# A change to a kernel

A Trainium2 kernel in raw Bass. Each change is traced through the code before it is run; then its result is given, and at the end why.

## The inputs

From the reference program:

~~~python
D_MODEL = 1024
BATCH = 1
SEQ = 512
DEPTH = 1
DEC_BATCH = 8
DEC_SEQ = 1
PAST_LEN = 1024
PAGE_SIZE = 128
N_META = 16
N_HEADS = 8
HEAD_DIM = 64
ATTN_WIDTH = N_HEADS * HEAD_DIM
N_IDX_HEADS = 8
IDX_DIM = 64
TOPK_MAX = 256
N_BUCKETS = 32
MAX_DISTANCE = 128
POOL_WINDOWS = (2, 4, 8, 16)
POOL_GROUPS = 4
POOL_WIDTH = D_MODEL // 2
POOL_GROUP_DIM = POOL_WIDTH // POOL_GROUPS
POOL_STATE = 15
N_EXPERTS = 32
TOP_EXPERTS = 4
D_EXPERT = D_MODEL
SWIGLU_LIMIT = 7.0
SWIGLU_ALPHA = 1.702
MOE_BLOCK = 64
Q_BLOCK = 128
EPS = 1e-6
SEG_WIDTHS = (ATTN_WIDTH, ATTN_WIDTH, ATTN_WIDTH, N_IDX_HEADS * IDX_DIM, IDX_DIM, N_IDX_HEADS, POOL_WIDTH, D_MODEL, D_MODEL)
IN_WIDTH = sum(SEG_WIDTHS)
kernel_name = 'dsa_pool_moe_hybrid_step'
_drawn_inputs = setup_inputs
def setup_inputs(seed: int = 0) -> dict:
    key = jax.random.key(seed)
    ks = jax.random.split(key, 24)
    f32 = jnp.float32
    n_pages = PAST_LEN // PAGE_SIZE
    n_used = DEC_BATCH * n_pages
    n_pool = n_used + n_used // 4
    def nrm(k, shape, scale):
        return jax.random.normal(k, shape, f32) * scale
    return {
        'x_prompt': nrm(ks[0], (BATCH, SEQ, D_MODEL), 1.0),
        'x_sample': nrm(ks[1], (DEC_BATCH, DEC_SEQ, D_MODEL), 1.0),
        'cache_k': nrm(ks[2], (DEPTH, n_pool, PAGE_SIZE, N_HEADS, HEAD_DIM), 1.0),
        'cache_v': nrm(ks[3], (DEPTH, n_pool, PAGE_SIZE, N_HEADS, HEAD_DIM), 1.0),
        'cache_kidx': nrm(ks[4], (DEPTH, n_pool, PAGE_SIZE, IDX_DIM), 1.0),
        'state_pool': nrm(ks[5], (DEPTH, DEC_BATCH, POOL_STATE, POOL_WIDTH), 1.0),
        'page_table': jax.random.permutation(ks[6], n_pool)[:n_used].reshape(DEC_BATCH, n_pages).astype(jnp.int32),
        'meta_tokens': nrm(ks[7], (N_META, D_MODEL), 1.0),
        'rel_bias': nrm(ks[8], (N_BUCKETS, N_HEADS), 0.5),
        'g_mix': 1.0 + nrm(ks[9], (DEPTH, D_MODEL), 0.05),
        'w_in': nrm(ks[10], (DEPTH, D_MODEL, IN_WIDTH), D_MODEL ** -0.5),
        'w_pool_mix': nrm(ks[11], (DEPTH, POOL_GROUPS, POOL_GROUP_DIM, POOL_GROUP_DIM), POOL_GROUP_DIM ** -0.5),
        'pool_scale': 1.0 + nrm(ks[12], (DEPTH, POOL_WIDTH), 0.05),
        'w_br_attn': nrm(ks[13], (DEPTH, ATTN_WIDTH, D_MODEL), ATTN_WIDTH ** -0.5),
        'w_br_pool': nrm(ks[14], (DEPTH, POOL_WIDTH, D_MODEL), POOL_WIDTH ** -0.5),
        'w_out': nrm(ks[15], (DEPTH, D_MODEL, D_MODEL), D_MODEL ** -0.5),
        'g_ffn': 1.0 + nrm(ks[16], (DEPTH, D_MODEL), 0.05),
        'w_router': nrm(ks[17], (DEPTH, D_MODEL, N_EXPERTS), D_MODEL ** -0.5),
        'b_router': nrm(ks[18], (DEPTH, N_EXPERTS), 0.01),
        'w_gate_up': nrm(ks[19], (DEPTH, N_EXPERTS, D_MODEL, 2 * D_EXPERT), D_MODEL ** -0.5),
        'b_gate_up': nrm(ks[20], (DEPTH, N_EXPERTS, 2 * D_EXPERT), 0.01),
        'w_down': nrm(ks[21], (DEPTH, N_EXPERTS, D_EXPERT, D_MODEL), D_EXPERT ** -0.5),
        'b_down': nrm(ks[22], (DEPTH, N_EXPERTS, D_MODEL), 0.01),
        'g_final': 1.0 + nrm(ks[23], (D_MODEL,), 0.05),
    }
def setup_inputs(seed=0):
    import zlib
    import numpy as np
    out = dict(_drawn_inputs(seed))
    spreads = {}
    factors = {'b_gate_up': 8.0, 'b_down': 8.0}
    for name, (base, spread) in spreads.items():
        noise = np.random.default_rng([zlib.crc32(name.encode()), seed]).standard_normal(out[name].shape)
        drawn = base * np.exp(spread * noise) if base else spread * noise
        out[name] = jnp.asarray(drawn.astype(out[name].dtype))
    for name, factor in factors.items():
        out[name] = (out[name] * factor).astype(out[name].dtype)
    return out
~~~

## The kernel

This version passes the check below. Parts that the changes do not touch are left out, as marked.

~~~python
from contextlib import ExitStack
import concourse.bass as bass
import numpy as np
from concourse import mybir
F32 = mybir.dt.float32
BF16 = mybir.dt.bfloat16
I32 = mybir.dt.int32
U32 = mybir.dt.uint32
ALU = mybir.AluOpType
ACT = mybir.ActivationFunctionType
AX = mybir.AxisListType
POOL = mybir.EngineType.Pool
SP = mybir.EngineType.SP
P = 128
D = 1024
KD = D // P
META, SEQ, NS = 16, 512, 8
NP_ = META + SEQ
NT = NP_ + NS
HALF = NT // 2
NQ = NT - META
HQ = NQ // 2
NTILE = 5
TAIL = NT - 4 * P
QT = SEQ // P
H, HD = 8, 64
AW = H * HD
PAGE, NPAGE, NPOOL = 128, 8, 80
PAST = PAGE * NPAGE
KEYS_S = PAST + 1
TOPK_P = min(256, SEQ // 4)
TOPK_S = min(256, KEYS_S // 4)
NB = 32
PG = 4
NE, TOPE = 32, 4
CAP = 96
SLOTS = 128
GRP = 32
PASSES = -(-NQ // CAP)
SELS = NE + 1
ROUNDS = 3
SEG = 512
STRIP = 640
OUT = -1.0e30
NONCAUSAL = -3.0e38
TAKEN = -3.3e38
EPS = 1e-6
PAD = 16
RING = 4096
KEYS = [META + P * (t + 1) for t in range(QT)]
TROWS = [P, P, P, P, NS]
SCORE_AT = {3: 0, 2: 528, 1: 928, 0: 1200}
SCORE_W = 1344
C_ID, C_TRI, C_IOTA, C_EXP, C_TOK, C_TRASH, C_RCNT, C_WSEL, C_VALID, C_SELG, C_G32, C_SELM, C_H8, C_W = \
    0, 128, 256, 352, 384, 389, 390, 454, 462, 463, 527, 655, 659, 667
def build_step(nc, xT, xnat, consts, g_mix, w_mt, w_v, w_mix, pool_scale, w_bra, w_brp, w_out,
# ... lines 57 to 60 left out
    with ctx:
        def sb(name, shape, dt=F32):
            return ctx.enter_context(nc.sbuf_tensor(name, shape, dt))
        def sem(name):
            return ctx.enter_context(nc.semaphore(name))
        def dram(name, shape, dt=F32):
            return nc.dram_tensor(name, shape, dt).ap()
# ... lines 68 to 70 left out
        W6 = sb("weight_ring", [P, 6 * RING])
        X1 = sb("region_x1", [P, KD * NT])
        X2 = sb("region_x2", [P, KD * NT])
        KI = sb("region_ki", [P, NT])
        WR = sb("region_w", [P, 4 * 1024])
# ... lines 76 to 92 left out
        with ExitStack() as early:
            HR, QK, QI, VN = [early.enter_context(nc.sbuf_tensor(name, [P, n], F32)) for name, n in
                              (("region_h", KD * NT), ("region_qk", 8 * NT), ("region_qi", 4 * NT), ("region_v", NTILE * AW))]
        XR = sb("region_experts", [P, 2176 + 7 * SEG + KD * CAP])
# ... lines 97 to 102 left out
        def rows_of(t):
            return slice(META + P * t, META + P * t + TROWS[t])
        def part(region, at, *shape):
            n = int(np.prod(shape))
            v = region[:, at:at + n]
            names = "abcd"[:len(shape)]
            if len(shape) == 1:
                return v
            return v.rearrange(f"p ({' '.join(names)}) -> p {' '.join(names)}", **dict(zip(names[1:], shape[1:])))
        def slot(n):
            return n * RING
        ident = cst[:, C_ID:C_ID + P]
# ... lines 115 to 147 left out
        pt_m = [part(W6, slot(2) + 2048 + P * n, P) for n in range(2)]
# ... lines 149 to 153 left out
        lg2 = [part(W6, slot(5) + 1056 * n, 1056) for n in range(2)]
# ... lines 155 to 172 left out
        def xn(t):
            return part(QK, D * t, D) if t < 4 else part(VN, 0, D)
        def hf(t):
            return part(X2, D * t, D) if t < 4 else part(VN, D, D)
# ... lines 177 to 207 left out
        def small(at, n=1):
            return smalls[:, at:at + n]
# ... lines 210 to 217 left out
        rsum = small(149, 40)
        rms = small(189, 5)
        rms2 = small(194, 5)
        eps_t = small(200)
        sum4 = small(201, 5)
        gcol = [small(206 + n) for n in range(2)]
        spare = small(208)
        unused = [small(209 + n) for n in range(2)]
        top_v = part(WR, 3936, NTILE, 8)
        top_i = part(WR, 3976, NTILE, 8).bitcast(U32)
        PS = ctx.enter_context(nc.psum_tensor("PS", [P, 8, 512], F32))
        PSF = PS[:, :, :].rearrange("p a b -> p (a b)")
        def bank(n, w=512, at=0):
            return PSF[:, 512 * n + at:512 * n + at + w]
        PB = [PS[:, 0:2, :], PS[:, 2:4, :]]
        GB = [PS[:, 2 * n:2 * n + 2, :] for n in range(4)]
        AB = [PSF[:, 4 * 512:6 * 512], PSF[:, 6 * 512:8 * 512]]
        SB_ = [PSF[:, 0:1024], PSF[:, 6 * 512:8 * 512]]
        PTB = [bank(2), bank(3)]
        RX = bank(1)
        SS = PS[:, 4:6, :]
        PTM = [bank(5, P)] + [bank(7, P, P)] * (QT - 1)
        L_g = [bank(4, 256), bank(5, 256)]
        L_n = [bank(6, 1)[0:32], bank(7, 1)[0:32]]
        O_g = [bank(5), bank(6)]
        AO = [bank(4), bank(5)]
        names = """Lqk_done acc_done acc_init actT_ready act_full act_taken all_added ao_scaled ao_taken
        as_ready attn_s_done b_mult b_rows_in b_wide_done bd_in bias_in biased causal_done clamp_done
        cmp_ready cnt_ready cst_in dots_ready down_done dve_step dve_taken eps_set exp_done exps_done fin_gb
        fin_rs fin_sq fin_y back_ready gT_done gT_turned g_ready gate_picked gated gb_ready gcol_set gmix_in gx_ready
        hTe_ready h_done hfT_ready hfT_taken hf_done idx_kept idx_ready kidx_in kinew_set kvu late_in lgp_done lgs_done
        log_taken m_done m_ready mask_done mb_done mb_ready mq_done mxT_ready nmax_s og_ready om_done ones_set
        out_done po_step pool_done  pool_pad proj_done psT_ready ps_norm pt_ready ptm_taken pt_taken ptz_done
        pv_pair rank_ready relu_done rms_set round_done router_ready row_ms rsumT_ready rsum_set s_ready
        sel_ready sidx_taken sig_done slot5_set slot_ready slots_moved small_in smask_done sq_done sq_sum
        ss_ready stT_in strip_in sums_ready may turned unused_done up_full vm_in v_parts vnew_in vtail_out wblk_done
        wcol_in wiT_in wi_out wo0_in wo1_in wv_in xg_done xn_in xt_ready y_ready y_rest zero_late zero_rows zi_set
        zq_done zq_zero ztmp_in""".split()
        S = {n: sem(n) for n in names}
        w_full = [sem(f"w_full{n}") for n in range(4)]
        kv_full = [sem(f"kv_full{n}") for n in range(2)]
        r_full = [sem(f"ring_full{n}") for n in range(7)]
        gath = [sem(f"gathered{n}") for n in range(2)]
# ... lines 261 to 263 left out
        J_QI, J_KI, J_WI, J_K, J_Q, J_P, J_V, J_MIX, J_GATE = 0, 4, 5, 6, 10, 14, 18, 23, 27
        zq_v = zq[:, 0:1032].rearrange("p (c x) -> p c x", x=258)
        J_A, J_WO = 51, 59
        RANK = 1 + 2 * ((J_WO + 1) % 2)
        N_MT = 17
        ITEMS = N_MT + 3 * KD + KD
        def job_of(n):
            if n < 5:
                return J_QI + n
            if n < N_MT:
                return J_K + n - 5
            return J_GATE + n - N_MT if n < N_MT + 3 * KD else J_A + n - N_MT - 3 * KD
        DOTS = [(t, h) for t in (3, 2, 1, 0) for h in range(H)]
        ORDER = (3, 0, 1, 2)
        WO_ORDER = (0, 1, 2, 4, 3)
        HEADS = [(t, h) for t in ORDER for h in range(H)]
        def link(eng, ins, name, count):
            count[0] += 1
            ins.then_inc(S[name], 1)
            eng.wait_ge(S[name], count[0])
        block = ctx.enter_context(nc.Block())
        @block.sync
        def _(sp):
            def item(n):
                if n >= 4:
                    sp.wait_ge(S["proj_done"], job_of(n - 4) + 1)
                if n < N_MT:
                    src, w = w_mt[n], 1024
                elif n < N_MT + 3 * KD:
                    d, k = divmod(n - N_MT, 3)
                    src, w = ((w_mt[N_MT + 2 * d], 1024), (w_brp[d], 512), (w_mt[N_MT + 2 * d + 1], 1024))[k]
                else:
                    src, w = w_bra[n - N_MT - 3 * KD], 512
                sp.dma_start(wring[:, n % 4, 0:w], src).then_inc(w_full[n % 4], 16)
            def pages(n):
                if n >= 2:
                    sp.wait_ge(S["kvu"], n - 1)
                cache = cache_kT if n < NS else cache_v
                b = n % NS
                _, found = nc.values_load_multi_w_load_instructions(pt_sb[0:1, NPAGE * b:NPAGE * b + NPAGE], [SP], min_val=0, max_val=NPOOL - 1)
                for j, page in enumerate(found):
                    sp.dma_start(kv[n % 2][:, j, :], cache[bass.ds(page, 1)].rearrange("a p x -> (a p) x")).then_inc(kv_full[n % 2], 16)
# ... lines 306 to 327 left out
            for n in range(9, 12):
                item(n)
            sp.wait_ge(S["dots_ready"], len(DOTS))
            sp.wait_ge(S["zi_set"], 16 * 16)
            sp.dma_start(o_state, state[:, 1:, :]).then_inc(S["out_done"], 16)
            pages(0)
            pages(1)
            for n in range(12, N_MT):
                item(n)
            sp.wait_ge(S["dots_ready"], len(DOTS) + 1)
            sp.dma_start(bias_sb, bias_s).then_inc(S["bias_in"], 16)
            for n in range(2, NS + 2):
# ... lines 340 to 361 left out
            def ring_load(c, e):
                if c < 4:
                    src = w_gu[bass.ds(e, 1), c].rearrange("a p x -> (a p) x")
                else:
                    src = w_down[bass.ds(e, 1), c - 4].rearrange("a p x -> (a p) x")
                sp.dma_start(W6[:, slot(c):slot(c + 1)], src).then_inc(r_full[c], 16)
            def second_load(e, u):
                src = w_gu[bass.ds(e, 1), 1].rearrange("a p x -> (a p) x")
                sp.dma_start(W7[:, :] if u else W6[:, slot(1):slot(2)], src).then_inc(r_full[6 if u else 1], 16)
            def bias_load(e):
                sp.dma_start(b_rows[0:P:GRP, :], b_gu[bass.ds(e, 1)].rearrange("a j x -> (a j) x")).then_inc(S["b_rows_in"], 16)
            sp.wait_ge(S["kvu"], 2 * NS)
            sp.dma_start(wo[0], w_out[0]).then_inc(S["wo0_in"], 16)
            sp.dma_start(wo[1], w_out[1]).then_inc(S["wo1_in"], 16)
            sp.wait_ge(S["ao_scaled"], QT + 1)
            for n in range(N_MT + 4 + 3 * KD, ITEMS):
                item(n)
# ... lines 379 to 413 left out
            def experts(b, first):
                with sp.Fori(first, NE // 2) as i:
                    for u in range(2):
                        load(b, i * 2 + u, u)
# ... lines 418 to 435 left out
        def _(po):
# ... lines 437 to 473 left out
            def diagonal(t):
                return score[:, SCORE_AT[t] + META + P * t:SCORE_AT[t] + KEYS[t]]
# ... lines 476 to 509 left out
            def add_mask(i):
                t, h = HEADS[i]
                w = KEYS[t]
                back = 512 - META - P * t
                po.tensor_tensor(mb[i % 2][:, 0:w], score[:, SCORE_AT[t]:SCORE_AT[t] + w], strip[:, h, back:back + w], ALU.add)\
                    .then_inc(S["mb_done"], 1)
                po.wait_ge(S["mb_done"], i + 1)
            for d in range(KD):
                if d == KD - 1:
                    po.wait_ge(S["og_ready"], 2)
                    po.wait_ge(S["mask_done"], QT)
                    link(po, po.affine_select(out=diagonal(0), in_=diagonal(0), compare_op=ALU.is_ge, fill=OUT, base=0,
                                              pattern=[[-1, P]], channel_multiplier=1), "po_step", n)
# ... lines 523 to 541 left out
            def gather(b, e, u):
                po.wait_ge(S["idx_ready"], b * SELS + e + 1)
                po.sem_inc(S["may"], 1)
                po.indirect_dma_start(xg[u][:, :], None, h_rows, bass.IndirectOffsetOnAxis(ap=idx_i[u][:, :], axis=0),
                                      bounds_check=NQ - 1, oob_is_err=False)\
                    .then_inc(gath[u], 16)
# ... lines 548 to 562 left out
            def experts(b, first=False):
                gather(b, 0, 0)
                with po.Fori(0, NE // 2 - 1 if first else NE // 2) as i:
                    pair(b, i, first)
                if not first:
                    po.wait_ge(scat[1], (b * (NE // 2) + NE // 2) * 16)
            def last_pair():
                pair(0, NE // 2 - 1, True, True)
# ... lines 571 to 581 left out
        def _(act):
            def take(j, dst, src, func=ACT.Copy, scale=1.0):
                act.wait_ge(S["proj_done"], j + 1)
                return nc.scalar.activation(dst, src, func, scale=scale)
            def wide(j):
                return PB[j % 2][:, :, 0:HALF]
            def wide_q(j):
                return PB[j % 2][:, :, 0:HQ]
            def halves(ap):
                return ap.rearrange("p (a b) -> p a b", a=2)
# ... lines 592 to 601 left out
            act.activation(halves(kiT[0:64]), wide(J_KI)[0:64], ACT.Copy)
            act.activation(halves(kiT[64:P]), wide(J_KI)[0:64], ACT.Copy).then_inc(S["act_taken"], 1)
            act.wait_ge(S["proj_done"], J_WI + 1)
            nc.scalar.activation(wi_nat[:, 0:4, :], PB[J_WI % 2][:, 0, 0:32].rearrange("p (t h) -> p t h", h=H), ACT.Copy)
            nc.scalar.activation(wi_nat[0:NS, 4, :], PB[J_WI % 2][0:NS, 0, 32:40], ACT.Copy).then_inc(S["act_taken"], 1)
            for i, (t, h) in enumerate(DOTS):
                act.wait_ge(S["dots_ready"], i + 1)
                if i >= 2:
                    act.wait_ge(S["acc_done"], i - 1)
                act.activation(relu_p[i % 2][:, 0:KEYS[t]], AB[i % 2][:, 0:KEYS[t]], ACT.Relu)\
                    .then_inc(S["relu_done"], 1)
                if i % 8 == 1 and i > 8:
                    c = i // 8 - 1
                    take(J_K + c, halves(kT[:, c, :]), wide(J_K + c)).then_inc(S["act_taken"], 1)
            take(J_K + 3, halves(kT[:, 3, :]), wide(J_K + 3)).then_inc(S["act_taken"], 1)
            act.wait_ge(S["dots_ready"], len(DOTS) + 1)
            act.activation(relu_s, PSF[:, 4 * 512:4 * 512 + KEYS_S], ACT.Relu).then_inc(S["relu_done"], 1)
            for c in range(4):
# ... lines 620 to 622 left out
            for hp in range(2):
                for g in range(2):
                    act.activation(zq_v[64 * hp:64 * hp + 64, :, 128 * g + hp:128 * g + hp + 121:40],
                                   qT[64 * hp:64 * hp + 64, :, NP_ + 4 * g:NP_ + 4 * g + 4], ACT.Copy).then_inc(S["zq_done"], 1)
            act.wait_ge(S["pool_pad"], 1)
            for g in range(PG):
# ... lines 629 to 632 left out
            for q in range(3):
                act.activation(vN[0:TAIL, 4, P * q:P * q + P], PB[(J_V + 4) % 2][32 * q:32 * q + TAIL, 0, 0:P], ACT.Copy)
            act.activation(vN[0:TAIL, 4, 3 * P:AW], PB[(J_V + 4) % 2][96:96 + TAIL, 0, 0:P], ACT.Copy).then_inc(S["act_taken"], 1)
            for g in range(PG):
                act.wait_ge(S["small_in"], 80)
                take(J_MIX + g, halves(pT[:, g, PAD + META:]), wide_q(J_MIX + g), scale=psc_sb[:, g:g + 1]).then_inc(S["act_taken"], 1)
            act.wait_ge(S["acc_done"], len(DOTS))
            act.wait_ge(S["sidx_taken"], 1)
            act.wait_ge(S["pool_done"], PG)
            for d in range(KD):
                j = J_GATE + 3 * d
                take(j, halves(sbb[:, d, META:NT]), wide_q(j), ACT.Sigmoid).then_inc(S["act_taken"], 1)
                if d == 0:
                    act.wait_ge(S["out_done"], 16 * 4)
                else:
                    act.wait_ge(S["b_mult"], d)
                act.wait_ge(S["proj_done"], j + 2)
                nc.scalar.activation(halves(btmp[:, META:NT]), wide_q(j + 1), ACT.Copy).then_inc(S["act_taken"], 1)
                take(j + 2, halves(sga[:, d, META:NT]), wide_q(j + 2), ACT.Sigmoid).then_inc(S["act_taken"], 1)
                if d == 0:
                    act.wait_ge(S["nmax_s"], 1)
                    for g in range(2):
                        act.activation(lg_s[:, g, :], lg_s[:, g, :], ACT.Exp, bias=nmx2[:, g:g + 1], accum_out=es2[:, g:g + 1])\
                            .then_inc(S["exps_done"], 1)
            def pt_out(i):
                t = HEADS[i][0]
                act.wait_ge(S["pt_ready"], i + 1)
                if i >= 4:
                    act.wait_ge(S["pv_pair"], i // 2 - 1)
                full = (t + 1) * P
                act.activation(pt[i % 4][:, 0:full], PTB[i % 2][:, 0:full], ACT.Copy).then_inc(S["pt_taken"], 1)
                if i % H == H - 1:
                    n = i // H
                    if n >= 2:
                        act.wait_ge(S["pv_pair"], 4 * n - 4)
                    act.activation(pt_m[n % 2], PTM[n], ACT.Copy).then_inc(S["ptm_taken"], 1)
            def ao_out(n):
                act.wait_ge(S["pv_pair"], 4 * n + 4)
                act.activation(attnT[:, :, rows_of(ORDER[n])], AO[n % 2].rearrange("p (c r) -> p c r", c=4), ACT.Copy)\
                    .then_inc(S["ao_taken"], 1)
            for i, (t, h) in enumerate(HEADS):
                w = KEYS[t]
                act.wait_ge(S["lgp_done"], i + 1)
                act.activation(lg[i % 4][:, 0:w], lg[i % 4][:, 0:w], ACT.Exp, bias=nmax[:, i:i + 1], scale=-1.0,
                               accum_out=esum[:, i:i + 1]).then_inc(S["exp_done"], 1)
                if i >= 2:
                    pt_out(i - 2)
                if h == 3 and i > H:
                    ao_out(i // H - 1)
            pt_out(len(HEADS) - 2)
            pt_out(len(HEADS) - 1)
            ao_out(QT - 1)
            def hfT_out(n):
                r = TROWS[WO_ORDER[n]]
                act.wait_ge(S["hfT_ready"], n + 1)
                if n >= 2:
                    act.wait_ge(S["router_ready"], n - 1)
                act.activation(hfT[n % 2][:, :, 0:r], PSF[:, 3072:3072 + KD * r].rearrange("p (k r) -> p k r", k=KD),
                               ACT.Copy).then_inc(S["hfT_taken"], 1)
            for n, t in enumerate(WO_ORDER):
                r = TROWS[t]
# ... lines 694 to 705 left out
            def hTe_out(n):
                act.wait_ge(S["xt_ready"], n)
                act.activation(hTe[0].rearrange("p (a k) s -> p a (k s)", a=2), PS[:, 5:7, 0:4 * CAP], ACT.Copy).then_inc(S["hTe_ready"], 1)
            tA = bank(7).rearrange("p (k s) -> p k s", k=4)
            def pair(b, i, first=False, last=False):
                for u in range(2):
# ... lines 712 to 715 left out
                    act.wait_ge(S["turned"], ne * 2 + 1)
                    act.activation(actT[:, 0:4, :], tA[:, :, 0:CAP], ACT.Copy)
                    act.activation(actT[:, 4:8, 64:CAP], tA[:, :, CAP:SLOTS], ACT.Copy).then_inc(S["actT_ready"], 1)
                    act.wait_ge(S["clamp_done"], ne * 2 + 2)
                    act.activation(sg_t[1][0:64], gate_t[1][0:64], ACT.Sigmoid, scale=1.702).then_inc(S["sig_done"], 1)
                    if last and u == 1:
                        act.activation(warm, eps_t, ACT.Sqrt)
                    act.wait_ge(S["turned"], ne * 2 + 2)
                    act.activation(actT[:, 4:8, 0:64], tA[:, :, 0:64], ACT.Copy).then_inc(S["actT_ready"], 1)
                    if last and u == 1:
                        act.wait_ge(S["down_done"], ne * 2 + 2)
                        act.activation(y_last[0:CAP, 0:512], bank(3)[0:CAP], ACT.Copy)
                        act.activation(y_last[0:64, 768:D], bank(4, 256)[64:SLOTS], ACT.Copy).then_inc(S["y_ready"], 1)
                        continue
                    act.wait_ge(scat[u], (b * (NE // 2) + i + (1 if u == 0 or first else 0)) * 16)
# ... lines 731 to 733 left out
                    act.activation(ysc[u][0:64, 512:768], bank(4, 256)[0:64], ACT.Copy)
                    act.activation(ysc[u][0:64, 768:D], bank(4, 256)[64:SLOTS], ACT.Copy).then_inc(S["y_ready"], 1)
            def experts(b, first=False):
                hTe_out(b + 1)
                with act.Fori(0, NE // 2 - 1 if first else NE // 2) as i:
                    pair(b, i, first)
            def last_pair():
                pair(0, NE // 2 - 1, True, True)
# ... lines 742 to 757 left out
        def _(pe):
            used = [0]
            def free(j):
                if j < 2:
                    return
                if j - 2 < J_A:
                    pe.wait_ge(S["act_taken"], j - 1)
                else:
                    pe.wait_ge(S["dve_taken"], j - 1 - J_A)
            def project(j, lhs, rhs, nk, item=True, width=HALF):
                free(j)
                if item:
                    n = used[0]
                    pe.wait_ge(w_full[n % 4], 16 * (n // 4 + 1))
                for a in range(2):
                    for k in range(nk):
                        mm = pe.matmul(PB[j % 2][:, a, 0:width], lhs(k), rhs(k)[:, width * a:width * a + width],
                                       start=(k == 0), stop=(k == nk - 1))
                mm.then_inc(S["proj_done"], 1)
                used[0] += item
            def w(k):
                return wring[:, used[0] % 4, P * k:P * k + P]
            def hk(k):
                return hT[:, k, :]
            def xq(k):
                return xw[:, k, META:NT]
            def hq(k):
                return hT[:, k, META:NT]
# ... lines 786 to 809 left out
            def key_part(c, e):
                j, n = J_K + c, used[0] + c
                if e == 0:
                    free(j)
                    pe.wait_ge(w_full[n % 4], 16 * (n // 4 + 1))
                a = e // 4
                for k in range(2 * (e % 4), 2 * (e % 4) + 2):
                    mm = pe.matmul(PB[j % 2][:, a, 0:HALF], wring[:, n % 4, P * k:P * k + P], hk(k)[:, HALF * a:HALF * a + HALF],
                                   start=(k == 0), stop=(k == KD - 1))
                if e == 7:
                    mm.then_inc(S["proj_done"], 1)
# ... lines 821 to 835 left out
            used[0] += 4
            pe.wait_ge(S["relu_done"], len(DOTS))
            pe.wait_ge(S["zi_set"], 16 * 16)
            pe.wait_ge(S["kinew_set"], 2)
# ... lines 840 to 845 left out
            project(J_Q, w, hq, KD, width=HQ)
            pe.wait_ge(S["relu_done"], len(DOTS) + 1)
            pe.wait_ge(S["wblk_done"], 1)
            for a in range(3):
# ... lines 850 to 896 left out
            def sample_max():
                pe.wait_ge(S["lgs_done"], 1)
                pe.transpose(bank(7, P)[0:2], mx2, ident).then_inc(S["mxT_ready"], 1)
            def sample_max_back():
                pe.wait_ge(S["mq_done"], 1)
                pe.transpose(bank(7, 2, P), mq4, ident[0:2, 0:2]).then_inc(S["mb_ready"], 1)
            def sample_sums():
                pe.wait_ge(S["exps_done"], 2)
                pe.matmul(bank(7, 2, 132), same32, es2, start=True, stop=True).then_inc(S["sums_ready"], 1)
            def sample_turn():
                pe.wait_ge(S["ps_norm"], 2)
                for g in range(2):
                    for u in range(2):
                        mm = pe.transpose(bank(7, P, P * (2 * g + u)), lg_s[:, g, P * u:P * u + P], ident)
                mm.then_inc(S["psT_ready"], 1)
            def pv_sample(b):
# ... lines 913 to 917 left out
                for u in range(2):
                    for j in range(4):
                        mm = pe.matmul(O_g[g][32 * j:32 * j + 32], ptz[:, 4 * (2 * g + u) + j, 32 * m:32 * m + 32], kv[n % 2][:, 2 * j + u, :],
                                       start=(m == 0 and u == 0), stop=(m == 3 and u == 1 and j > 0), skip_group_check=True)
                mm.then_inc(S["kvu"], 1)
                if m == 3:
# ... lines 924 to 926 left out
            def sample_out(g):
                pe.wait_ge(S["om_done"], g + 1)
                for c in range(4):
                    mm = pe.matmul(bank(7 - 3 * g, 4, 4 * c), om[:, g, P * c:P * c + P], selm, start=True, stop=True)
                mm.then_inc(S["as_ready"], 1)
# ... lines 932 to 946 left out
                if d == 1:
                    sample_turn()
                if 2 <= d < 6:
                    pv_sample(2 * d - 3)
                if d >= 6:
                    sample_out(d - 6)
            def logits(i):
                t, h = HEADS[i]
                if i >= 2:
                    pe.wait_ge(S["lgp_done"], i - 1)
                hp = 64 * (h % 2)
                for a in range(0, KEYS[t], 512):
                    z = min(KEYS[t], a + 512)
                    mm = pe.matmul(SB_[i % 2][:, a:z], qT[hp:hp + 64, h // 2, rows_of(t)], kT[hp:hp + 64, h // 2, a:z],
                                   start=True, stop=True)
                mm.then_inc(S["s_ready"], 1)
            def turn(i):
                t, h = HEADS[i]
                pe.wait_ge(S["exp_done"], i + 1)
                if i >= 2:
                    pe.wait_ge(S["pt_taken"], i - 1)
                if i % 2:
                    n, c = i // H, i % H // 2
                    if c == 0 and n >= 2:
                        pe.wait_ge(S["ptm_taken"], n)
                    pe.matmul(PTM[n][32 * c:32 * c + 32], lg2[i // 2 % 2][:, 0:2 * META], ident, start=True, stop=True)
                for a in range(0, (t + 1) * P, P):
                    mm = pe.transpose(PTB[i % 2][:, a:a + P], lg[i % 4][:, META + a:META + a + P], ident)
                mm.then_inc(S["pt_ready"], 1)
            def values(c, n):
                i = H * n + 2 * c
                t = ORDER[n]
                pe.wait_ge(S["pt_taken"], i + 2)
                if c == 0 and n >= 2:
                    pe.wait_ge(S["ao_taken"], n - 1)
                for a in range(t + 1):
                    for hp in range(2):
                        mm = pe.matmul(AO[n % 2][64 * hp:64 * hp + 64, c * P:c * P + P], vN[:, a, P * c + HD * hp:P * c + HD * hp + HD],
                                       pt[(i + hp) % 4][:, P * a:P * a + P], start=(c == 0 and a == 0), stop=False, skip_group_check=True)
                if c == 3:
                    pe.wait_ge(S["ptm_taken"], n + 1)
                    for k in range(4):
                        mm = pe.matmul(AO[n % 2][:, k * P:k * P + P], v_meta[:, k * P:k * P + P], pt_m[n % 2],
                                       start=False, stop=True, skip_group_check=True)
                mm.then_inc(S["pv_pair"], 1)
            pe.wait_ge(S["vm_in"], 16 * H)
            pe.wait_ge(S["act_taken"], J_A)
            logits(0)
            pe.wait_ge(S["attn_s_done"], 2)
            logits(1)
            def turn_sums(n):
                pe.wait_ge(S["rsum_set"], n + 1)
                pe.wait_ge(S["ao_scaled"], n + 1)
                for c in range(4):
                    mm = pe.transpose(RX[:, c * P:c * P + P], rsum_x[:, 2 * c:2 * c + 2, :].rearrange("p a d -> p (a d)"), ident)
                mm.then_inc(S["rsumT_ready"], 1)
            PAIRS = len(HEADS) // 2
            for m in range(1, PAIRS + 2):
                if m < PAIRS:
                    logits(2 * m)
                    logits(2 * m + 1)
                if m <= PAIRS:
                    turn(2 * m - 2)
                    turn(2 * m - 1)
                if m >= 2:
                    values((2 * m - 4) % H // 2, (2 * m - 4) // H)
                if m % 4 == 1 and m > 4:
                    turn_sums(m // 4 - 1)
            pe.wait_ge(S["ao_scaled"], QT + 1)
            pe.wait_ge(S["lgp_done"], len(HEADS))
            pe.wait_ge(S["pt_taken"], len(HEADS))
            for d in range(KD):
                project(J_A + d, w, lambda k: attnT[:, k, META:NT], 4, width=HQ)
# ... lines 1020 to 1022 left out
            def hf_turn(n):
                t = WO_ORDER[n]
                r = TROWS[t]
                if n:
                    pe.wait_ge(S["hfT_taken"], n)
                pe.wait_ge(S["hf_done"], n + 1)
                for k in range(KD):
                    mm = pe.transpose(PSF[:, 3072 + r * k:3072 + r * k + r], hf(t)[0:r, P * k:P * k + P], ident[0:r, 0:r])
                mm.then_inc(S["hfT_ready"], 1)
            def route(n):
                r = TROWS[WO_ORDER[n]]
                pe.wait_ge(S["hfT_taken"], n + 1)
                if n >= 2:
                    pe.wait_ge(S["log_taken"], n - 1)
                for k in range(KD):
                    mm = pe.matmul(bank(4 + n % 2, NE)[0:r], hfT[n % 2][:, k, 0:r], wr_sb[:, k, :], start=(k == 0), stop=(k == KD - 1))
                mm.then_inc(S["router_ready"], 1)
            def rank(n):
                t = WO_ORDER[n]
                pe.wait_ge(S["m_ready"], n + 1)
                mm = pe.matmul(bank(RANK, NE, NE * t), tri, rt_m[:, t, :], start=True, stop=(n == 0))
                if n:
                    mm = pe.matmul(bank(RANK, NE, NE * t), ones[:, :], rt_before[:, n, :], start=False, stop=True)
                return mm
            def out_half(n, a, ks):
                t = WO_ORDER[n]
                for k in ks:
                    mm = pe.matmul(PB[(J_WO + n) % 2][:, a, :], sga[:, k, rows_of(t)], wo[a][:, k, :], start=(k == 0), stop=(k == KD - 1))
                return mm
# ... lines 1052 to 1075 left out
            def pick(n, e, u):
                pe.wait_ge(S["cmp_ready"], n)
                for t in range(NTILE):
                    mm = pe.matmul(bank(6, 6, 400 + 8 * u), cmpm[u][:, t, :], gx[:, t, bass.ds(e, 1), :].rearrange("p a x -> p (a x)"),
                                   start=(t == 0), stop=(t == NTILE - 1))
                mm.then_inc(S["slot_ready"], 1)
            def pick_rows_first():
                pe.wait_ge(S["cmp_ready"], 1)
                for t in range(NTILE):
                    mm = pe.matmul(bank(6, 3, 400), cmpm[0][:, t, :], gx[:, t, 0, 0:3], start=(t == 0), stop=(t == NTILE - 1))
                mm.then_inc(S["slot_ready"], 1)
            def turn_gates():
                pe.wait_ge(S["g_ready"], 1)
                for t in range(4):
                    pe.matmul(bank(2, P, P * t)[CAP:P], rt_g[:, t, :], ident, start=True, stop=True)
                pe.matmul(bank(7, P)[CAP:P], rt_g[:, 4, :], ident, start=True, stop=True).then_inc(S["gT_turned"], 1)
            def pick_gates_first():
                pe.wait_ge(S["gx_ready"], 1)
                pe.matmul(bank(RANK, NE, NE * NTILE), ones[:, :], rt_before[:, NTILE, :], start=True, stop=True)
                for t in range(NTILE):
                    mm = pe.matmul(bank(RANK, 3, 200), cmpm[0][:, t, :], gx[:, t, 0, 3:6], start=(t == 0), stop=(t == NTILE - 1))
                mm.then_inc(S["gate_picked"], 1)
            def turn_rows_first(half):
                pe.wait_ge(gath[0], half * 16)
                for k in range(KD):
                    mm = pe.transpose(bank(5 + k // 4, CAP, CAP * (k % 4)), xg[0][0:CAP, P * k:P * k + P], ident[0:CAP, 0:CAP])
                mm.then_inc(S["xt_ready"], 1)
            def weights(c, u):
                if c == 1 and u:
                    return W7[:, :].rearrange("p (k x) -> p k x", k=KD)
                return W6[:, slot(c):slot(c + 1)].rearrange("p (k x) -> p k x", k=KD)
            w_dn = W6[:, slot(4):slot(6)].rearrange("p (k x) -> p k x", k=KD)
            def gu_round(out, u, units, ks=range(KD)):
                for k in ks:
                    for j, (c, g) in enumerate(units):
                        mm = pe.matmul(out[GRP * j:GRP * j + GRP], hTe[u][:, k, GRP * g:GRP * g + GRP], weights(c, u)[:, k, :], start=(k == 0), stop=(k == KD - 1))
                if k == KD - 1:
                    mm.then_inc(S["round_done"], 1)
            def down_wide(ks):
                for k in ks:
                    for j, (q, g) in enumerate(((0, 0), (0, 1), (0, 2), (1, 2))):
                        pe.matmul(bank(3)[GRP * j:GRP * j + GRP], actT[:, k, GRP * g:GRP * g + GRP], w_dn[:, k, 512 * q:512 * q + 512],
                                  start=(k == 0), stop=(k == KD - 1))
            def down_rest(ks):
                for k in ks:
                    for j, (q, g) in enumerate(((2, 0), (2, 1), (3, 0), (3, 1))):
                        mm = pe.matmul(bank(4, 256)[GRP * j:GRP * j + GRP], actT[:, k, GRP * g:GRP * g + GRP], w_dn[:, k, 256 * q:256 * q + 256],
                                       start=(k == 0), stop=(k == KD - 1))
                return mm
# ... lines 1125 to 1157 left out
            def experts(b, first=False):
                if first:
                    pick_rows_first()
                    turn_gates()
                else:
                    pick(b * SELS + 1, 0, 0)
                turn_rows_first(b * (NE // 2 + 1) + 1)
                if first:
                    pick_gates_first()
                    pe.wait_ge(S["zero_late"], 2)
                with pe.Fori(0, NE // 2 - 1 if first else NE // 2) as i:
                    pair(b, i, first)
            def last_pair():
                pair(0, NE // 2 - 1, True, True)
# ... lines 1172 to 1193 left out
        def _(dve):
            n = [0]
            L = lambda ins: link(dve, ins, "dve_step", n)
# ... lines 1197 to 1224 left out
            for i, (t, h) in enumerate(DOTS):
# ... lines 1226 to 1231 left out
                else:
                    dve.wait_ge(S["acc_done"], i)
                    dve.scalar_tensor_tensor(out=sc, in0=rl, scalar=wi_nat[:, t, h:h + 1], in1=sc,
                                             op0=ALU.mult, op1=ALU.add).then_inc(S["acc_done"], 1)
            dve.wait_ge(S["dots_ready"], len(DOTS) + 2)
            dve.tensor_copy(score_s[0:NS], PSF[0:NS, 4 * 512:4 * 512 + KEYS_S]).then_inc(S["sidx_taken"], 1)
            dve.wait_ge(S["sidx_taken"], 1)
            def top(sc, rows, k):
                for _ in range(k // 8):
                    L(dve.max(out=max8[0:rows], in_=sc))
                    L(dve.match_replace(out=sc, in_to_replace=max8[0:rows], in_values=sc, imm_value=TAKEN))
# ... lines 1243 to 1265 left out
            def top_tile(t):
                sc = score[:, SCORE_AT[t]:SCORE_AT[t] + KEYS[t]]
                dve.wait_ge(S["causal_done"], QT - t)
                top(sc, P, TOPK_P)
                dve.tensor_scalar(sc, sc, (NONCAUSAL + TAKEN) / 2, OUT, ALU.is_gt, ALU.mult).then_inc(S["mask_done"], 1)
# ... lines 1271 to 1276 left out
            for g in range(2):
                ins = dve.tensor_scalar(dnew[:, g, :], ident[0:32, 0:32], lg_s[0:32, g, 256:257], None, ALU.mult)
            ins.then_inc(S["ptz_done"], 1)
            dve.wait_ge(S["psT_ready"], 1)
            for m in range(4):
                ins = dve.tensor_copy(ptz[:, :, 40 * m:40 * m + 8], bank(7).rearrange("p (q x) -> p q x", x=32)[:, :, 8 * m:8 * m + 8])
            ins.then_inc(S["ptz_done"], 1)
            for t in (1, 2, 3):
                top_tile(t)
            for g in range(2):
                dve.wait_ge(S["og_ready"], g + 1)
                dve.tensor_tensor(om[:, g, :].rearrange("p (h d) -> p h d", h=H), O_g[g].rearrange("p (h d) -> p h d", h=H),
                                  head8.unsqueeze(2).broadcast_to([P, H, HD]), ALU.mult).then_inc(S["om_done"], 1)
            dve.wait_ge(S["act_taken"], J_A)
            for g in range(2):
                dve.wait_ge(S["as_ready"], g + 1)
                dve.tensor_copy(attnT[:, :, NP_ + 4 * g:NP_ + 4 * g + 4], bank(7 - 3 * g, 16).rearrange("p (c m) -> p c m", c=4))\
                    .then_inc(S["attn_s_done"], 1)
            def spread_sums(n):
                dve.wait_ge(S["exp_done"], H * n + H)
                if n:
                    dve.wait_ge(S["rsumT_ready"], n)
                L(dve.reciprocal(rsum[:, H * n:H * n + H], esum[:, H * n:H * n + H]))
                dve.tensor_copy(rsum_x, rsum[:, H * n:H * n + H].unsqueeze(2).broadcast_to([P, H, HD])).then_inc(S["rsum_set"], 1)
            def scale_out(n):
                dve.wait_ge(S["ao_taken"], n + 1)
                dve.wait_ge(S["rsumT_ready"], n + 1)
                o = attnT[:, :, rows_of(ORDER[n])]
                dve.tensor_tensor(o, RX.rearrange("p (c r) -> p c r", c=4), o, ALU.mult).then_inc(S["ao_scaled"], 1)
            dve.sem_inc(S["ao_scaled"], 1)
            for i, (t, h) in enumerate(HEADS):
                w = KEYS[t]
                dve.wait_ge(S["s_ready"], i + 1)
                dve.wait_ge(S["mb_done"], i + 1)
                if i >= 4:
                    dve.wait_ge(S["pt_ready"], i // 2 * 2 - 2)
                dve.tensor_tensor_reduce(lg[i % 4][:, 0:w], SB_[i % 2][:, 0:w], mb[i % 2][:, 0:w], -1.0, 3.0e38,
                                         ALU.add, ALU.min, nmax[:, i:i + 1]).then_inc(S["lgp_done"], 1)
                if i > H and h == 1:
                    spread_sums(i // H - 1)
                if i > H and h == 7:
                    scale_out(i // H - 1)
            spread_sums(QT - 1)
            scale_out(QT - 1)
            dve.wait_ge(S["b_mult"], KD)
            for d in range(KD):
                j = J_A + d
                dve.wait_ge(S["proj_done"], j + 1)
                m = sga[:, d, META:NT].rearrange("p (a b) -> p a b", a=2)
                dve.tensor_tensor(m, PB[j % 2][:, :, 0:HQ], m, ALU.mult).then_inc(S["dve_taken"], 1)
                dve.wait_ge(S["dve_taken"], d + 1)
                dve.tensor_tensor(sga[:, d, META:NT], sga[:, d, META:NT], sbb[:, d, META:NT], ALU.add).then_inc(S["m_done"], 1)
            def norm_rows(n):
                t = WO_ORDER[n]
                r = TROWS[t]
                dve.wait_ge(S["row_ms"], 2 * n + 2)
                L(dve.reciprocal(rms[0:r, t:t + 1], rms[0:r, t:t + 1]))
                dve.scalar_tensor_tensor(out=hf(t)[0:r], in0=xn(t)[0:r], scalar=rms[0:r, t:t + 1], in1=gffn[0:r],
                                         op0=ALU.mult, op1=ALU.mult).then_inc(S["hf_done"], 1)
            def find(n):
                t = WO_ORDER[n]
                r = TROWS[t]
                dve.wait_ge(S["router_ready"], n + 1)
                dve.tensor_tensor(rt_log[0:r, t, :], bank(4 + n % 2, NE)[0:r], rt_br[0:r], ALU.add).then_inc(S["log_taken"], 1)
# ... lines 1341 to 1344 left out
                L(dve.tensor_tensor(rt_eq[:, t], iota_e.unsqueeze(1).broadcast_to([P, TOPE, NE]),
                                    rt_e[:, t, 0:TOPE].unsqueeze(2).broadcast_to([P, TOPE, NE]), ALU.is_equal))
                ins = dve.tensor_reduce(rt_m[:, t, :], rt_eq[:, t].rearrange("p k e -> p e k"), AX.X, ALU.add)
                if t == 4:
                    L(ins)
                    ins = dve.tensor_tensor(rt_m[:, 4, :], rt_m[:, 4, :], valid.broadcast_to([P, NE]), ALU.mult)
                ins.then_inc(S["m_ready"], 1)
                dve.wait_ge(S["m_ready"], n + 1)
            def add_before(n):
                m = rt_m[:, WO_ORDER[n], :]
                if n == 0:
                    L(dve.tensor_copy(rt_before[:, 1, :], m))
                else:
                    L(dve.tensor_tensor(rt_before[:, n + 1, :], rt_before[:, n, :], m, ALU.add))
# ... lines 1359 to 1425 left out
            def last_rows():
                L(dve.scalar_tensor_tensor(out=idx_t[0:CAP], in0=iota_e[0:CAP, 0:NTILE], scalar=-float(P),
                                           in1=idx_f[0:CAP].broadcast_to([CAP, NTILE]), op0=ALU.mult, op1=ALU.add))
                dve.tensor_tensor(back[0:CAP], iota_row[0:CAP].unsqueeze(1).broadcast_to([CAP, NTILE, P]),
                                  idx_t[0:CAP].unsqueeze(2).broadcast_to([CAP, NTILE, P]), ALU.is_equal).then_inc(S["back_ready"], 1)
            def compare(e, u):
                dve.tensor_tensor(cmpm[u], iota_b.unsqueeze(1).broadcast_to([P, NTILE, SLOTS]),
                                  posv[:, :, bass.ds(e, 1)].broadcast_to([P, NTILE, SLOTS]), ALU.is_equal).then_inc(S["cmp_ready"], 1)
# ... lines 1434 to 1447 left out
            def keep(u):
                dve.tensor_copy(idx_y[u][0:CAP, :], idx_i[u][0:CAP, :]).then_inc(S["idx_kept"], 1)
            def turn_rows(u):
                rows = xg[u].rearrange("p (k x) -> p k x", k=KD)
                for g in range(CAP // GRP):
                    for q in range(4):
                        ins = dve.transpose(hTe[u][32 * q:32 * q + 32, :, GRP * g:GRP * g + GRP],
                                            rows[GRP * g:GRP * g + GRP, :, 32 * q:32 * q + 32])
                ins.then_inc(S["hTe_ready"], 1)
            def index(nsel, u, floats=False):
                slot_rows(nsel, u, gate=True, floats=floats)
# ... lines 1459 to 1516 left out
            def experts(b, first=False):
                compare(0, 0)
                if first:
                    gates()
                else:
                    index(b * SELS + 1, 0)
                dve.wait_ge(S["idx_ready"], b * SELS + 1)
                keep(0)
                with dve.Fori(0, NE // 2 - 1 if first else NE // 2) as i:
                    pair(b, i, first)
            def last_pair():
                pair(0, NE // 2 - 1, True, True)
# ... lines 1529 to 1538 left out
            def fin_row(t):
                r = TROWS[t]
                dve.wait_ge(S["fin_rs"], t + 1)
                L(dve.reciprocal(rms2[0:r, t:t + 1], rms2[0:r, t:t + 1]))
                dve.scalar_tensor_tensor(out=yf[t][0:r], in0=yf[t][0:r], scalar=rms2[0:r, t:t + 1], in1=gfin[0:r],
                                         op0=ALU.mult, op1=ALU.mult).then_inc(S["fin_y"], 1)
# ... lines 1545 to 1572 left out
def buckets(dist):
    n = np.maximum(dist, 0)
    exact = NB // 2
    large = exact + (np.log(np.maximum(n, 1) / exact) / np.log(128 / exact) * (NB - exact)).astype(np.int64)
    return np.where(n < exact, n, np.minimum(large, NB - 1))
def kernel(**inputs):
# ... lines 1579 to 1584 left out
    def tiles(w):
        return w.reshape(KD, P, -1, P).transpose(2, 1, 0, 3)
    gates = np.stack([tiles(gb), tiles(ga)], axis=1).reshape(2 * KD, P, KD, P)
    w_mt = np.concatenate([tiles(qi), tiles(np.concatenate([ki, wi, np.zeros((D, P - HD - H), np.float32)], axis=1)), tiles(k), tiles(q), tiles(p), gates])
    def rows4(w):
        return w.reshape(4, P, KD, P).transpose(2, 1, 0, 3).reshape(KD, P, 512)
# ... lines 1591 to 1628 left out
    for name, a in arrays.items():
        a = np.ascontiguousarray(a)
        feed[name] = a
        args.append(nc.dram_tensor(name, a.shape, mybir.dt.from_np(a.dtype), kind="ExternalInput").ap())
    for name, shape in outs:
        args.append(nc.dram_tensor(name, shape, F32, kind="ExternalOutput").ap())
# ... lines 1635 to 1645 left out
~~~

## The check

Each version is built for the chip and then run in the instruction-level simulator with its race detector on. The run must end, and the outputs must be finite and agree with the reference within bounds. A version can fail by a data race, a semaphore race, a deadlock, NaN or inf, wrong values, a read of memory that it has not written, or a refusal by the build. The simulator fills memory that was never written with NaN and refuses most reads of bytes that still belong to an earlier tile.

## Change 1, to the kernel above

~~~diff
--- before.py
+++ after.py
@@ -236,7 +236,6 @@
         PTB = [bank(2), bank(3)]
         RX = bank(1)
         SS = PS[:, 4:6, :]
-        PTM = [bank(5, P)] + [bank(7, P, P)] * (QT - 1)
         L_g = [bank(4, 256), bank(5, 256)]
         L_n = [bank(6, 1)[0:32], bank(7, 1)[0:32]]
         O_g = [bank(5), bank(6)]
@@ -661,11 +660,6 @@
                     act.wait_ge(S["pv_pair"], i // 2 - 1)
                 full = (t + 1) * P
                 act.activation(pt[i % 4][:, 0:full], PTB[i % 2][:, 0:full], ACT.Copy).then_inc(S["pt_taken"], 1)
-                if i % H == H - 1:
-                    n = i // H
-                    if n >= 2:
-                        act.wait_ge(S["pv_pair"], 4 * n - 4)
-                    act.activation(pt_m[n % 2], PTM[n], ACT.Copy).then_inc(S["ptm_taken"], 1)
             def ao_out(n):
                 act.wait_ge(S["pv_pair"], 4 * n + 4)
                 act.activation(attnT[:, :, rows_of(ORDER[n])], AO[n % 2].rearrange("p (c r) -> p c r", c=4), ACT.Copy)\
@@ -965,11 +959,6 @@
                 pe.wait_ge(S["exp_done"], i + 1)
                 if i >= 2:
                     pe.wait_ge(S["pt_taken"], i - 1)
-                if i % 2:
-                    n, c = i // H, i % H // 2
-                    if c == 0 and n >= 2:
-                        pe.wait_ge(S["ptm_taken"], n)
-                    pe.matmul(PTM[n][32 * c:32 * c + 32], lg2[i // 2 % 2][:, 0:2 * META], ident, start=True, stop=True)
                 for a in range(0, (t + 1) * P, P):
                     mm = pe.transpose(PTB[i % 2][:, a:a + P], lg[i % 4][:, META + a:META + a + P], ident)
                 mm.then_inc(S["pt_ready"], 1)
@@ -984,7 +973,7 @@
                         mm = pe.matmul(AO[n % 2][64 * hp:64 * hp + 64, c * P:c * P + P], vN[:, a, P * c + HD * hp:P * c + HD * hp + HD],
                                        pt[(i + hp) % 4][:, P * a:P * a + P], start=(c == 0 and a == 0), stop=False, skip_group_check=True)
                 if c == 3:
-                    pe.wait_ge(S["ptm_taken"], n + 1)
+                    pe.wait_ge(S["ptm_taken"], 4 * n + 4)
                     for k in range(4):
                         mm = pe.matmul(AO[n % 2][:, k * P:k * P + P], v_meta[:, k * P:k * P + P], pt_m[n % 2],
                                        start=False, stop=True, skip_group_check=True)
@@ -1303,6 +1292,14 @@
                 dve.wait_ge(S["rsumT_ready"], n + 1)
                 o = attnT[:, :, rows_of(ORDER[n])]
                 dve.tensor_tensor(o, RX.rearrange("p (c r) -> p c r", c=4), o, ALU.mult).then_inc(S["ao_scaled"], 1)
+            def turn_meta(p):
+                n, c = divmod(p, 4)
+                dve.wait_ge(S["exp_done"], 2 * p + 2)
+                if c == 0 and n >= 2:
+                    dve.wait_ge(S["pv_pair"], 4 * n - 4)
+                for q in range(4):
+                    ins = dve.transpose(pt_m[n % 2][32 * c:32 * c + 32, 32 * q:32 * q + 32], lg2[p % 2][32 * q:32 * q + 32, 0:2 * META])
+                ins.then_inc(S["ptm_taken"], 1)
             dve.sem_inc(S["ao_scaled"], 1)
             for i, (t, h) in enumerate(HEADS):
                 w = KEYS[t]
@@ -1312,10 +1309,13 @@
                     dve.wait_ge(S["pt_ready"], i // 2 * 2 - 2)
                 dve.tensor_tensor_reduce(lg[i % 4][:, 0:w], SB_[i % 2][:, 0:w], mb[i % 2][:, 0:w], -1.0, 3.0e38,
                                          ALU.add, ALU.min, nmax[:, i:i + 1]).then_inc(S["lgp_done"], 1)
+                if i >= 3 and i % 2:
+                    turn_meta(i // 2 - 1)
                 if i > H and h == 1:
                     spread_sums(i // H - 1)
                 if i > H and h == 7:
                     scale_out(i // H - 1)
+            turn_meta(len(HEADS) // 2 - 1)
             spread_sums(QT - 1)
             scale_out(QT - 1)
             dve.wait_ge(S["b_mult"], KD)
~~~

### Trace

1. The diff, hunk by hunk.
   - `PTM` goes away: PSUM bank 5 columns 0:128, and bank 7 columns 128:256.
   - ACT `pt_out` loses the copy `PTM[n]` to `pt_m[n % 2]`, its `pv_pair` wait and its `ptm_taken` increment.
   - PE `turn` loses the identity matmul of `lg2[i // 2 % 2][:, 0:2 * META]` and the wait on `ptm_taken` n.
   - PE `values` now waits `ptm_taken >= 4 * n + 4` instead of n + 1.
   - DVE gains `turn_meta(p)`: four 32x32 transposes from `lg2[p % 2]` into `pt_m[n % 2]`, then one `ptm_taken` increment.
   - DVE calls it at odd i >= 3 with p = i // 2 - 1, and once more after the loop with p = 15.

2. Values. The old matmul gave `lg2[:, 0:32].T @ ident`, a [32, 128] block at rows 32c of `PTM[n]`, with c = i % H // 2. Pair p has i = 2p + 1, so n = p // 4 and c = p % 4, which is `divmod(p, 4)`. The buffer index was i // 2 % 2 = p % 2, the same. The new block q writes `pt_m[32c + j, 32q + r] = lg2[32q + r, j]`. Over q = 0..3 that covers 128 columns, and over c = 0..3 it covers 128 rows. Every element of `pt_m` gets the value that the matmul and copy gave it, so `v_meta` still matches.

3. Legality. The Trainium skill's VectorE page states that the DVE transpose works on 32x32 blocks, SBUF to SBUF. Each call has 32 input partitions starting at 32q, 32 columns, and an output starting at 32c. `part(W6, ...)` yields F32 for `lg2` and `pt_m`. Does the builder accept 4-byte blocks moving between quadrants? `turn_rows` already moves 32-row blocks from partition 32g to partition 32q, for an `hTe` that multiplies F32 `W6` weights. A transpose has one tensor input, so the two-input quadrant hang condition is not met.

4. Read after write on `lg2`. `turn_meta(0)` runs at i = 3 and waits `exp_done >= 2`, which covers ACT's exponentials 0 and 1 in `lg[0]` and `lg[1]`. A middle trip, i = 19, has p = 8 and waits 18, covering heads 16 and 17. The last call has p = 15 and waits 32. Each count matches the pair read.

5. Could `lg2` be overwritten before its transpose? Pair p is transposed at i = 2p + 3. At i = 2p + 2 and 2p + 3 the DVE wrote pair p + 1, in the other 1056 columns. The next write to pair p's buffer is DVE's `tensor_tensor_reduce` at i = 2p + 4, after the transposes on the same queue. The Trainium skill's PSUM page calls the VectorE queue strict FIFO, and the VectorE page says the next op does not start until the pipe empties. It warns about read-after-write without a semaphore; this is a read followed by a write. The later ACT in-place exponential waits `lgp_done >= 2p + 5`, incremented by that DVE write. PE's reads remain covered by `pt_ready >= i // 2 * 2 - 2`: at i = 4 that is 2, and at i = 20 it is 18.

6. Does PE read a complete `pt_m`? The first meta matmuls are `values(3, 0)`, with `ptm_taken >= 4`; increments come from p = 0..3, one each. For n = 3 the wait is 16, and p = 15 supplies the sixteenth. Only the fourth transpose of each call increments, and it completes last on the FIFO queue. Only DVE increments the semaphore now, and no ACT increment is left in the printed code, so no foreign increment can satisfy the wait.

7. Write after read on `pt_m`. `pt_m[0]` is reused at p = 8, behind `pv_pair >= 4`. `values` increments once per c, so 4 means that n = 0, c = 3 has completed, and its four meta matmuls are the last reads. At p = 12 the wait is 8, which covers n = 1 and `pt_m[1]`. Calls c = 1..3 follow c = 0 on DVE. Closed.

8. Can the new waits form a cycle? PE runs `values(3, n)` at m = 4n + 5 and needs p = 4n + 3, which DVE issues at i = 8n + 9.
   - That trip needs `s_ready >= 8n + 10`. PE issues `logits(8n + 9)` at m = 4n + 4, one trip earlier.
   - It needs `pt_ready >= 8n + 6`, from `turn(8n + 5)` at m = 4n + 3.
   - It needs `exp_done >= 8n + 8`. ACT reaches exponential 8n + 7 after `pt_out(8n + 4)`, whose waits are `pt_ready` 8n + 5 and `pv_pair` 4n + 1. For n = 0 that is `values(0, 0)` at m = 2; for n = 1, 5 comes from m = 6. Both are before m = 4n + 5.
   - ACT's `ao_out(n)` comes after exponential 8n + 11, beyond what this trip needs.
   
   The DVE wait for `pv_pair` 4 sits at i = 19. PE has issued `logits(19)` at m = 9, after `values(3, 0)` at m = 5. The wait for 8 sits at i = 27, m = 13, while `values(3, 1)` is at m = 9.

9. The end. After i = 31, `turn_meta(15)` needs only `exp_done` 32. ACT's last exponential depends on `lgp_done` 32 and `pt_out(28)`, whose `pv_pair` wait is 13, from m = 14. PE's `values(3, 3)` at m = 17 then gets 16. `spread_sums(3)` and `scale_out(3)` follow, and `ao_out(3)` gets `pv_pair` 16. `turn_sums(3)` at m = 17 comes after `values(3, 3)`. No cycle.

10. Waits that left. ACT's `pv_pair >= 4n - 4` at i = 8n + 7 was weaker than `pt_out`'s own `i // 2 - 1`, which is 4n + 2. PE's wait on `ptm_taken` n protected only `PTM`. Dropping PTM removes a use of bank 5, shared with `AO[1]`, and of bank 7, shared with `SB_[1]`; no access is added there. The `S["pt_taken"]` counts do not change.

11. What stood in `pt_m` before? DVE's first write now follows `exp_done` 2 instead of ACT's write after `pt_ready` 8. The aliases of slot 2 columns 2048:2304 lie partly in lines left out. Before this point DVE has passed `act_taken >= J_A`, both `as_ready` counts and `mb_done >= 4`, so the printed sample stages of PE, ACT and DVE lie behind it. The printed lines show no live reader.

12. Later loads. The final `lg2` read precedes `scale_out(3)` on DVE, and SP waits `ao_scaled >= QT + 1` before the items after attention; with the initial `sem_inc`, that means all four `scale_out` calls. The printed SP calls that could refill slots 2 and 5 follow that wait. PE finishes `pt_m` before `ao_taken` 4. The `wo` loads start earlier, but the old kernel also held `lg2` and `pt_m` live through them.

13. Name check: `n, c` inside `turn_meta` are local, and `L`'s counter list `n` is untouched, because `turn_meta` does not call `L`.

14. Weighing. Counts, values, reuse and progress close. The riskiest new access is the DVE read of `lg2` followed one trip later by DVE's own overwrite, closed by FIFO order, and by `lgp_done` towards ACT. The residue is the earlier first write to `pt_m` against aliases in the left-out lines. A pass is forecast.

Verdict before the run: it passes the check (chance of passing: 88 in 100).

### Result

The version failed with a data race.

~~~text
RaceCondition: Single-core race (core 0)
WRITE(weight_ring) without proper synchronization with prior op READ(weight_ring) which is DVE instruction #296, but this WRITE is only synchronized with DVE instructions through #293.
Prior Instruction I-8263 : DVE StreamTranspose wait:S[exp_done]>=2 out=[dt.float32@weight_ring_set+10240:[[24576, 32], [1, 32]]] in=[dt.float32@weight_ring_set+20480:[[24576, 32], [1, 32]]] 
Current Instruction I-8270 : DVE TENSOR_TENSOR_REDUCE_ADD_MIN wait:S[pt_ready]>=2 out=[dt.float32@weight_ring_set+20480:[[24576, 128], [2, 528]], dt.float32@smalls_set+73:[[212, 128], [1, 1]]] in=[dt.float32@PS_set:[[4096, 128], [1, 528]], dt.float32@weight_ring_set+10496:[[24576, 128], [1, 528]], 300000000000000000000000000000000000000, -1] isa_opcode=174 verify=True op_name=TENSOR_TENSOR_REDUCE_ADD_MIN rd1_en=True subdim=0 shape=CustomDveShape.TTSS imm2=0.0 row=1 perf_max=0 stateful=False 
~~~

## Trying a fix

Step 5 of the trace found this overlap and wrongly left it to the DVE queue's order. The q = 0 transpose in `turn_meta(0)`, #296, reads `lg2[0]`, which the reduce at i = 4 overwrites. Its `pt_ready` wait counts PE's reads; with its other waits it covers DVE only through #293. It lacks a DVE wait on `ptm_taken`.

~~~diff
--- before.py
+++ after.py
@@ -1308,4 +1308,5 @@
                 if i >= 4:
                     dve.wait_ge(S["pt_ready"], i // 2 * 2 - 2)
+                    dve.wait_ge(S["ptm_taken"], i // 2 - 1)
                 dve.tensor_tensor_reduce(lg[i % 4][:, 0:w], SB_[i % 2][:, 0:w], mb[i % 2][:, 0:w], -1.0, 3.0e38,
                                          ALU.add, ALU.min, nmax[:, i:i + 1]).then_inc(S["lgp_done"], 1)
~~~

Reduces i = 2p + 4 and 2p + 5 overwrite pair p's buffer and now wait for count p + 1, raised by the last transpose of `turn_meta(p)`. That call stands at i = 2p + 3, so the wait cannot deadlock. PE's counts 4n + 4 stay as they are. `pt_m` reuse is already ordered through `pv_pair`, behind PE's `ptm_taken` wait. The remaining risk is a later access in left-out lines to slots 2 or 5; a pass is more likely. Chance of passing: 88 in 100.

The patched version passed the check.

The run confirms that the added `ptm_taken` wait removes the reported race and that no other fault shows in this check; the patched version was not run on a chip. The patch cures the fault with a wait on the completion of the last transpose of the reading `turn_meta` call and keeps the whole change. It gives up any overlap of an even trip's reduce with the transposes just before it; at odd trips it repeats a count already reached.

## Why change 1 failed

The rule that decides comes from the message: program order on DVE does not count as synchronization between an earlier read and a later write. Before the change the reader of the meta columns of both heads was PE's matmul over `lg2[...][:, 0:2 * META]`, issued ahead of the transposes that raise `pt_ready`, so DVE's existing wait covered it.

Harm on a chip is not settled. The VectorE page reports stale same-engine reads after writes and calls DRAIN no data-visibility fence. It also gives a model in which a held instruction starts only when every earlier Vector instruction has finished. By that model the reduce behind `turn_meta` is held, because its SBUF input starts in quadrant 0 and the last transpose's input starts in quadrant 3. The message shows that the check does not count this as synchronization.

The trace in hindsight. Step 5 met the exact pair and closed it wrongly: "after the transposes on the same queue", with strict FIFO and an emptying pipe as the reason. Queue order was taken as a guarantee that the read ends before the write begins. The page it relied on calls DRAIN "a start-to-start gap, not a data-visibility fence" and says that an op that is not held starts earlier. Tracing the reduce's waits back at i = 4 would have shown the gap: `s_ready >= 5` comes from `logits(4)`, which waits `lgp_done >= 3`, the reduce of i = 2, and `pt_ready >= 2` reaches no further. What the wait on `mb_done` covers depends on Pool lines left out; the message settles that all the waits together reach only #293.

Step 10 listed the waits that left but missed a cover that left. Moving the read of `lg2` from PE to DVE emptied the wait of `i // 2 * 2 - 2` of its role as guard of the meta-column read; it still guards PE's transposes of the other columns.

Step 12 again leaned on order on DVE for the last `lg2` read. A semaphore chain closes it: `ptm_taken` 16, `pv_pair` 16, `ao_taken` 4, then `scale_out(3)`. Step 14 named the right access with the same false closure.

To carry over. When a read of a reused buffer moves onto the engine that overwrites it, find, before the overwrite, an explicit drain or the semaphore wait that cannot be met until the moved read has completed. The wait's count may come from the read itself, from a later instruction whose completion covers it, as the fourth transpose does here, or through a chain of waits on other engines. In this checker, order on the DVE queue does not serve, and the old wait may have covered only the old reader.
